# A change to a kernel

A Trainium2 kernel in raw Bass. Each change is traced through the code before it is run; then its result is given, and at the end why.

## The inputs

From the reference program:

~~~python
D_MODEL = 2048
BATCH = 1
SEQ = 256
DEPTH = 1
D_FF = 5632
CONV_WIDTH = 1024
CONV_K = 3
N_HEADS = 16
N_KV = 4
GROUP = N_HEADS // N_KV
HEAD_DIM = 64
ATTN_WIDTH = N_HEADS * HEAD_DIM
MIX_WIDTH = CONV_WIDTH + ATTN_WIDTH
KV_WIDTH = N_KV * HEAD_DIM
CMP_BLOCK = 32
CMP_STRIDE = 16
CMP_HIDDEN = 256
SLC_BLOCK = 64
SLC_TOPK = 16
N_LOCAL = 2
WINDOW = 512
Q_BLOCK = 128
N_GATES = 3
ROPE_THETA = 10000.0
EPS = 1e-6
NEG = -1e30
FORCE = 1e9
IN_WIDTH = 3 * CONV_WIDTH + ATTN_WIDTH + 6 * KV_WIDTH + N_GATES * N_HEADS
kernel_name = "hybrid_conv_nsa_macaron"
_drawn_inputs = setup_inputs
def setup_inputs(seed: int = 0) -> dict:
    key = jax.random.key(seed)
    ks = jax.random.split(key, 24)
    f32 = jnp.float32
    nrm = lambda k, shape, scale: (jax.random.normal(k, shape, f32) * scale)
    gain = lambda k, n: 1.0 + 0.02 * jax.random.normal(k, (DEPTH, n), f32)
    L = DEPTH
    return {
        "x": jax.random.normal(ks[0], (BATCH, SEQ, D_MODEL), f32),
        "ffn1_norm": gain(ks[1], D_MODEL),
        "ffn1_wg": nrm(ks[2], (L, D_MODEL, D_FF), D_MODEL ** -0.5),
        "ffn1_wu": nrm(ks[3], (L, D_MODEL, D_FF), D_MODEL ** -0.5),
        "ffn1_wd": nrm(ks[4], (L, D_FF, D_MODEL), D_FF ** -0.5),
        "mix_norm": gain(ks[5], D_MODEL),
        "w_in": nrm(ks[6], (L, D_MODEL, IN_WIDTH), D_MODEL ** -0.5),
        "conv_w": nrm(ks[7], (L, CONV_K, CONV_WIDTH), CONV_K ** -0.5),
        "cmp_k_w1": nrm(ks[8], (L, CMP_BLOCK, HEAD_DIM, CMP_HIDDEN), (CMP_BLOCK * HEAD_DIM) ** -0.5),
        "cmp_k_w2": nrm(ks[9], (L, CMP_HIDDEN, HEAD_DIM), CMP_HIDDEN ** -0.5),
        "cmp_k_pe": nrm(ks[10], (L, CMP_BLOCK, HEAD_DIM), 0.1),
        "cmp_v_w1": nrm(ks[11], (L, CMP_BLOCK, HEAD_DIM, CMP_HIDDEN), (CMP_BLOCK * HEAD_DIM) ** -0.5),
        "cmp_v_w2": nrm(ks[12], (L, CMP_HIDDEN, HEAD_DIM), CMP_HIDDEN ** -0.5),
        "cmp_v_pe": nrm(ks[13], (L, CMP_BLOCK, HEAD_DIM), 0.1),
        "conv_out_norm": gain(ks[14], CONV_WIDTH),
        "attn_out_norm": gain(ks[15], ATTN_WIDTH),
        "w_out": nrm(ks[16], (L, MIX_WIDTH, D_MODEL), MIX_WIDTH ** -0.5),
        "ffn2_norm": gain(ks[17], D_MODEL),
        "ffn2_wg": nrm(ks[18], (L, D_MODEL, D_FF), D_MODEL ** -0.5),
        "ffn2_wu": nrm(ks[19], (L, D_MODEL, D_FF), D_MODEL ** -0.5),
        "ffn2_wd": nrm(ks[20], (L, D_FF, D_MODEL), D_FF ** -0.5),
        "final_norm": 1.0 + 0.02 * jax.random.normal(ks[21], (D_MODEL,), f32),
    }
def setup_inputs(seed=0):
    import zlib
    import numpy as np
    out = dict(_drawn_inputs(seed))
    spreads = {}
    factors = {'ffn1_norm': 5.03,
     'cmp_k_pe': 5.458,
     'conv_out_norm': 5.827,
     'attn_out_norm': 5.85,
     'ffn2_norm': 8.0,
     'final_norm': 2.747}
    for name, (base, spread) in spreads.items():
        noise = np.random.default_rng([zlib.crc32(name.encode()), seed]).standard_normal(out[name].shape)
        drawn = base * np.exp(spread * noise) if base else spread * noise
        out[name] = __import__('jax').numpy.asarray(drawn.astype(out[name].dtype))
    for name, factor in factors.items():
        out[name] = (out[name] * factor).astype(out[name].dtype)
    return out
~~~

## The kernel

This version passes the check below. Parts that the changes do not touch are left out, as marked.

~~~python
import concourse.bass as bass
from concourse import mybir
from contextlib import ExitStack
F32 = mybir.dt.float32
F32R = mybir.dt.float32r
BF16 = mybir.dt.bfloat16
ALU = mybir.AluOpType
ACT = mybir.ActivationFunctionType
AX = mybir.AxisListType
P = 128
TOK = 256
NT = TOK // P
DM = 2048
FF = 5632
CH = 512
KD = DM // P
KF = FF // P
NFC = FF // CH
NDC = DM // CH
GK = 2
SLOTS = 4
# ... lines 22 to 24 left out
CMP_BLOCK, CMP_STRIDE, CMP_HID = 32, 16, 256
# ... lines 26 to 31 left out
JD = KD // GK
JF = KF // GK
JH = CT // GK
FFN_GROUPS = 2 * NFC * JD + NDC * JF
# ... lines 36 to 59 stand in the diff
def chunk_slot(n):
    return CHUNK_SLOTS * n + (len(down_job(0)) if n >= PART0[1] else 0)
def down_slot(part, h=0):
    return chunk_slot(PART0[part] + PARTN[part] - 1) + CHUNK_SLOTS + h * HALF[part]
def left_end(part, h):
    return max(p for p, (kind, _) in enumerate(DOWN[part][h]) if kind in (LEFT, PAIR2)) + 1
# ... lines 66 to 77 stand in the diff
            jobs.append(("down", part, h))
    return slots, jobs
PAIR_SLOTS, PAIR_JOBS = pairs()
def pair_no(f, c):
    return f * len(PAIR_SLOTS) + PAIR_SLOTS.index(c - FFN0[f])
def job_no(f, key):
    return f * len(PAIR_JOBS) + PAIR_JOBS.index(key)
def quad_no(f, n):
    part = int(n >= PART0[1])
    q = n - PART0[part]
    return f * sum(QUADS) + part * QUADS[0] + q if q < QUADS[part] else None
R_FFN1B, R_CONV, R_ATT, R_FFN2B = range(4)
def resid(stage, n):
    return NT * (stage * NDC + n + 1)
# ... lines 92 to 110 left out
MIX_ORDER = mixer_order()
AT = {key: MIX0 + n for n, key in enumerate(MIX_ORDER)}
FFN0 = [0, MIX0 + len(MIX_ORDER)]
# ... lines 114 to 123 left out
    return max(c for (jb, _), c in AT.items() if jb == job) + 1
# ... lines 125 to 128 left out
CONV_K_ORDER = [2, 3, 0, 1]
# ... lines 130 to 132 left out
RS_FFN1, RS_MIX, RS_CONV, RS_ATT, RS_FFN2, RS_FINAL = range(6)
# ... lines 134 to 146 left out
def mixer_banks():
# ... lines 148 to 164 left out
    first = {4: 2 * NDC, 5: 2 * NDC, 6: 0, 7: 0}
    seen, table = dict(first), {}
    for key, bank in uses:
        table[key] = (bank, seen[bank])
        seen[bank] += 1
    return table, extra, seen
def count(c, i=None, per=0):
    return c if i is None else i * per + c
def build_program(nc, a, out):
    USE, EXTRA, seen = mixer_banks()
    X_USE = {4: (0, NDC, seen[4]), 5: (0, NDC, seen[5])}
    def operand_use(which, b, n):
        return X_USE[4 + b][which] + n
    rows = lambda w: w.rearrange("(k p) n -> p k n", p=P)
    wg = [rows(a["ffn1_wg"][0]), rows(a["ffn2_wg"][0])]
    wu = [rows(a["ffn1_wu"][0]), rows(a["ffn2_wu"][0])]
# ... lines 181 to 188 left out
    at = [(nc.sbuf_base + 63) // 64 * 64]
# ... lines 190 to 213 left out
    w_hi = sb("w_hi", [P, SLOTS, GK, CH], F32R)
    w_lo = sb("w_lo", [P, SLOTS, GK, CH], F32R)
    h_at = at[0]
    hT_hi = sb("hT_hi", [P, KD, TOK], F32R)
    hT_lo = sb("hT_lo", [P, KD, TOK], F32R)
    zone = at[0]
    at[0] = h_at
    g_fin = sb("g_fin", [P, DM])
    at[0] = h_at + 4 * KD * TOK
    y_fin = sb("y_fin", [P, NT, DM])
    at[0] = zone
# ... lines 225 to 232 left out
    hs_hi = sb("hs_hi", [P, 2, 4, P], F32R)
    hs_at = at[0]
    hs_lo = sb("hs_lo", [P, 2, 4, P], F32R)
# ... lines 236 to 239 left out
    at[0] = wt_at
    wt = sb("wt", [P, 4, CH])
    at[0] = gs_at
    gs = sb("gs", [P, QUADS[0], 4, P])
    at[0] = hs_at
    hs = sb("hs", [P, 2, 4, P])
    at[0] = zone
# ... lines 247 to 277 left out
    at[0] = x_at
    q_st = sb("q_st", [P, HEADS // 2, 2, TOK], F32R)
    at[0] = kv_at
    v_st = sb("v_st", [P, NT, 2, KV, 2, HD], F32R)
    at[0] = blk_at
    p_kvc = sb("p_kvc", [P, NT, CH])
    at[0] = blk_at
    blk_st = sb("blk_st", [P, KD, 2, 2, KV * NCP], F32R)
    at[0] = blk_at
    aT_hi = sb("aT_hi", [P, CT, TOK], F32R)
    aT_lo = sb("aT_lo", [P, CT, TOK], F32R)
    at[0] = k_at
    ycT_hi = sb("ycT_hi", [P, CT, TOK], F32R)
    ycT_lo = sb("ycT_lo", [P, CT, TOK], F32R)
    at[0] = prob_at
# ... lines 293 to 295 left out
    at[0] = prob_at
    k_rot = sb("k_rot", [P, NT, 2, KV * HD])
    at[0] = prob_at + 8 * CONV
    qT = sb("qT", [P, 8, TOK])
    at[0] = prob_at
    att_sq = sb("att_sq", [P, CT, TOK])
    at[0] = u_at
# ... lines 303 to 308 left out
    at[0] = top
# ... lines 310 to 318 left out
    with ctx:
        ps = ctx.enter_context(nc.psum_tensor("ps", [P, 8, CH], F32))
# ... lines 321 to 324 left out
        group_done = sem("group_done")
# ... lines 326 to 341 left out
        vecs_ready = sem("vecs_ready")
        full = {b: sem(f"bank_full{b}") for b in (4, 5, 6, 7)}
        free = {b: sem(f"bank_free{b}") for b in (4, 5, 6, 7)}
        operand_hi = sem("operand_hi")
# ... lines 346 to 348 left out
        rs_done = sem("rs_done")
# ... lines 350 to 356 left out
        resid_done = sem("resid_done")
# ... lines 358 to 361 left out
        hs_full = sem("hs_full")
# ... lines 363 to 366 left out
        hs_lo_ready = sem("hs_lo_ready")
# ... lines 368 to 371 left out
        prod_d = sem("prod_d")
        prod_e = sem("prod_e")
        prod_f = sem("prod_f")
        prod1_copied = sem("prod1_copied")
        prod_free = sem("prod_free")
        prod_used = sem("prod_used")
        gate_added = sem("gate_added")
# ... lines 379 to 443 left out
        PROD1, PROD6, PROD5, PROD7 = 4, 5, 6, 7
        block = ctx.enter_context(nc.Block())
        @block.sync
        def _(sp):
            def load(c, src, i=None, per=0, halves=None):
                if c >= SLOTS:
                    sp.wait_ge(lo_ready, count(c - SLOTS + 1, i, per))
                s = c % SLOTS
                if halves is None:
                    sp.dma_start(raw[:, s, :, :], src).then_inc(landed[s], 16)
                else:
                    sp.dma_start(raw[:, s, :, 0:CMP_HID], halves[0]).then_inc(landed[s], 16)
                    sp.dma_start(raw[:, s, :, CMP_HID:CH], halves[1]).then_inc(landed[s], 16)
            def load_x(n):
                lo = n * CH
                if n == 0:
                    lo = CH // 2
                    sp.dma_start(x[:, :, 0:lo], x_in[:, :, 0:lo]).then_inc(x_half_landed, 16)
                    sp.dma_start(raw[:, 0, 0, :], wg[0][:, 0, 0:CH]).then_inc(w_half_landed, 16)
# ... lines 463 to 477 stand in the diff
                    c = c0 + chunk_slot(first)
                    with sp.Fori(0, chunks) as i:
                        for p, (kind, q) in enumerate(CHUNK):
                            w = wg[f] if kind in (GATE, PAIR) else wu[f]
                            load(c + p, w[:, GK * q:GK * q + GK, bass.ds(i * CH + first * CH, CH)], i, CHUNK_SLOTS)
                    c = c0 + down_slot(part)
                    for g, (h, p, kind, q) in enumerate(down_job(part)):
                        n = 2 * h + (kind in (RIGHT, PAIR2))
                        if f == part == 1 and h == 0 and kind == RIGHT and q == 0:
                            sp.wait_ge(group_done, c)
# ... lines 488 to 491 left out
            for (job, j), c in AT.items():
                if c in PARK_AT:
                    n, t = divmod(PARK_AT.index(c), NT)
                    cols = slice(n * CH, n * CH + CH)
                    sp.wait_ge(resid_done, resid(R_FFN1B, n))
                    sp.dma_start(x_parked[:, t, cols], x[:, t, cols]).then_inc(x_stored, 16)
                if c in BACK_AT:
                    n, t = divmod(BACK_AT.index(c), NT)
                    cols = slice(n * CH, n * CH + CH)
                    bank, u = USE["QK", NT * HEADS - 1]
                    sp.wait_ge(full[bank], u + 1)
                    sp.dma_start(x[:, t, cols], x_parked[:, t, cols]).then_inc(x_back[n], 16)
# ... lines 504 to 513 left out
            for t in range(NT):
                for q in range(2):
                    sp.wait_ge(final_dve, 2 * t + q + 1)
                    cols = slice(q * CH, (q + 1) * CH)
# ... lines 518 to 520 left out
        def _(pool):
# ... lines 522 to 585 left out
        def _(pe):
            mm = nc.tensor.matmul
            def group(c, i, per, hi, lo, k, banks, first, last, tiles=range(NT), signal=group_done, opened=(), skip=False):
                pe.wait_ge(lo_ready, count(c + 1, i, per))
                s = c % SLOTS
                for kk in range(GK):
                    for t, bank in enumerate(banks):
# ... lines 593 to 595 left out
                        x_hi = hi[:, k + kk, t * P:t * P + P]
                        x_lo = lo[:, k + kk, t * P:t * P + P]
                        begin = first and kk == 0 and t not in opened
                        mm(o, x_hi, w_hi[:, s, kk, :], start=begin, stop=False, skip_group_check=skip)
                        mm(o, x_hi, w_lo[:, s, kk, :], start=False, stop=False, skip_group_check=skip)
                        ins = mm(o, x_lo, w_hi[:, s, kk, :], start=False, stop=last and kk == GK - 1,
# ... lines 602 to 608 stand in the diff
                w = lambda u, kk: (w_hi[:, s + u, kk, :], w_lo[:, s + u, kk, :])
                d = lambda n: (wt_hi[:, n, :], wt_lo[:, n, :])
                def product(bank, left, right, start=False, stop=False):
                    o, (x_hi, x_lo), (y_hi, y_lo) = ps[:, bank, :], left, right
                    mm(o, x_hi, y_hi, start=start, stop=False, skip_group_check=True)
                    mm(o, x_hi, y_lo, start=False, stop=False, skip_group_check=True)
                    return mm(o, x_lo, y_hi, start=False, stop=stop, skip_group_check=True)
                no = pair_no(f, c)
                pe.wait_ge(lo_ready, count(c + 1, i, CHUNK_SLOTS))
                if first and job:
                    pe.wait_ge(prod_free, count(job, i, 1))
                product(PROD1, x(0, 0), w(0, 0), first, last)
# ... lines 621 to 629 stand in the diff
            def compressed_group(c, j):
                pe.wait_ge(lo_ready, c + 1)
                s = c % SLOTS
                for kk in range(GK):
                    for v in range(2):
                        o = ps[:, 4 + v, 0:CMP_HID]
                        b = blk_st[:, GK * j + kk, v, :, :].rearrange("p s n -> p (s n)")
                        cols = slice(v * CMP_HID, (v + 1) * CMP_HID)
                        mm(o, b, w_hi[:, s, kk, cols], start=j == 0 and kk == 0, stop=False)
                        ins = mm(o, b, w_lo[:, s, kk, cols], start=False, stop=j == JD - 1 and kk == GK - 1)
                ins.then_inc(group_done, 1)
            def job(c, n, hi, lo, pair, i=None, per=0, after={}, before={}, ends=True, start=0):
                for j in range(start, n):
                    for f in before.get(j, ()):
                        f()
                    group(c + j, i, per, hi, lo, GK * j, [2 * pair, 2 * pair + 1], j == 0, ends and j == n - 1)
                    for f in after.get(j, ()):
                        f()
            def to_bank(bank, n, i=None, per=0):
                if n:
                    pe.wait_ge(free[bank], count(n, i, per))
# ... lines 651 to 654 left out
            def x_transposes(which, n):
                if which == 0:
                    pe.wait_ge(x_landed[n], 16)
                else:
                    pe.wait_ge(resid_done, resid(R_FFN1B if which == 1 else R_ATT, n))
                    if which == 1 and n < 2:
                        pe.wait_ge(prod_free, job_no(0, ("down", 1, n)) + 1)
# ... lines 662 to 669 left out
            def first_transposes():
                pe.wait_ge(gains_landed, 16)
                pe.transpose(ps[:, 6, 0:KD], vec_rows[0:KD, :], consts[0:KD, 0:KD]).then_inc(vecs_full, 1)
# ... lines 673 to 678 left out
            def first_group():
                for kk in range(GK):
                    if kk == 0:
                        pe.wait_ge(first_lo, 2)
                    else:
                        pe.wait_ge(free[4], 1)
# ... lines 685 to 693 stand in the diff
            def vector_transposes():
                pe.wait_ge(small_landed, 16 * 10)
                pe.transpose(ps[:, 7, 0:NVEC], vec_rows[0:NVEC, :], consts[0:NVEC, 0:NVEC]).then_inc(vecs_full, 1)
            def warm_up(n):
                for _ in range(WARM[n]):
                    ins = mm(ps[:, 7, :], junk[:, 0:P], junk[:, 0:CH], start=True, stop=True)
                ins.then_inc(warm_done, 1)
                pe.wait_ge(warm_done, n + 1)
# ... lines 702 to 725 stand in the diff
                        pe.wait_ge(left_read, 4 * (2 * f + 1))
                    else:
                        pe.wait_ge(silu_done, count(2 * (NFC * f + n), i, 2))
                    for p, (kind, q) in enumerate(CHUNK):
                        if p == PAIRS_AT[0]:
                            if n == PART0[1]:
                                pe.wait_ge(right_read, NT * (2 * f + 2))
                            else:
                                pe.wait_ge(gu_done, count(2 * (NFC * f + n), i, 2))
# ... lines 735 to 741 left out
                def down(part):
# ... lines 743 to 749 left out
                    for g, (h, p, kind, q) in enumerate(order):
# ... lines 751 to 754 left out
                        if p == at_[h][0]:
                            if h and part == 0:
                                pe.wait_ge(right_read, NT * (2 * f + 1))
                            elif h:
                                pe.wait_ge(resid_done, resid(R_FFN2B if f else R_FFN1B, 1))
                                if f == 0:
                                    for b in range(2):
                                        pe.wait_ge(free[4 + b], operand_use(1, b, 0) + 1)
# ... lines 763 to 770 left out
                        elif kind in (LEFT, RIGHT):
                            group(c + g, None, 0, guT_hi, guT_lo, GK * q, [2 * kind, 2 * kind + 1], q == 0,
                                  kind == RIGHT and p == HALF[part] - 1, opened=(0,) if kind == RIGHT else (),
                                  skip=True)
# ... lines 775 to 964 left out
            def mixer():
# ... lines 966 to 994 left out
                for (job, j), c in AT.items():
# ... lines 996 to 1013 left out
                    else:
# ... lines 1015 to 1025 left out
                        hi, lo, k = (ycT_hi, ycT_lo, CONV_K_ORDER[j]) if n < NDC else (aT_hi, aT_lo, j)
# ... lines 1027 to 1036 left out
        def _(act):
# ... lines 1038 to 1045 left out
            def vectors():
# ... lines 1047 to 1049 left out
            def hi(c, i=None, per=0):
# ... lines 1051 to 1061 left out
            def job(c, n, i=None, per=0, after={}, start=0):
                for j in range(start, n):
                    hi(c + j, i, per)
                    for f in after.get(j, ()):
                        f()
# ... lines 1067 to 1074 left out
            def x_operand(which, n, b=None):
                vec0 = (V_FFN1, V_MIX, V_FFN2)[which]
                for b in range(2) if b is None else (b,):
                    scaled_operand(hT_hi, 4 * n + 2 * b, vec0, [(4 + b, operand_use(which, b, n))])
# ... lines 1079 to 1085 left out
            def x_square(phase, n, resid):
                square(phase, n, lambda: act.wait_ge(resid_done, resid))
            def root(phase):
                act.wait_ge(var_done, phase + 1)
                act.activation(var[:, phase, :], var[:, phase, :], ACT.Sqrt).then_inc(root_done, 1)
            def wt_high(f, c, half, i=None):
                act.wait_ge((t1_ready, t_ready)[half], count(pair_no(f, c) + 1, i, PAIRS))
                act.activation(wt_hi[:, 2 * half:2 * half + 2, :], wt[:, 2 * half:2 * half + 2, :],
                               ACT.Copy).then_inc(t_hi_ready, 1)
            def hi_pair2(c, i=None):
                s = c % SLOTS
                act.wait_ge(landed[s], landed_value(c, i, CHUNK_SLOTS))
                act.wait_ge(group_done, count(c - SLOTS + 1, i, CHUNK_SLOTS))
                act.activation(w_hi[:, s, 1, :], raw[:, s, 1, :], ACT.Copy).then_inc(hi_ready, 1)
            def slot(f, c, kind, i=None):
                if kind == PAIR2:
                    hi_pair2(c, i)
                    wt_high(f, c - 1, 1, i)
                else:
                    hi(c, i, CHUNK_SLOTS)
                    if kind == PAIR:
                        wt_high(f, c, 0, i)
            def product1_copy(f, key, last, i=None):
                job = job_no(f, key)
# ... lines 1110 to 1128 stand in the diff
                act.wait_ge(gu_moved, count(16 * QB * QB * (NFC * f + n + 1), i, 16 * QB * QB))
                part = int(n >= PART0[1])
                k = 4 * (n - PART0[part])
                dst = guT_hi[:, k:k + 4, :] if i is None else guT_hi[:, bass.ds(i * 4 + k, 4), :]
                act.activation(dst.rearrange("p k (g s) -> p k g s", s=SQ),
                               gu_raw[:, :, :, :].rearrange("p t a (k s) -> p k (t a) s", s=SQ),
                               ACT.Copy).then_inc(gu_hi, 1)
            def gs_high(n, quad, i=None):
                q = n - PART0[int(n >= PART0[1])]
                if quad is not None:
# ... lines 1139 to 1141 left out
                    act.activation(dst, src, ACT.Copy).then_inc(gs_hi_ready, 1)
            def ffn(f):
                c = FFN0[f]
                phase = RS_FFN2 if f else RS_FFN1
                if f == 0:
# ... lines 1147 to 1149 left out
                            act.wait_ge(x_half_landed, 16)
                            act.wait_ge(warm_done, 2)
                    sq = [lambda n=n: square(RS_FFN1, n, lambda: x_ready(n)) for n in range(NDC)]
# ... lines 1153 to 1169 stand in the diff
                            if p == 13:
                                gs_high(n - 1, quad_no(f, n - 1), i)
                        if n == PART0[1] and p == 0:
# ... lines 1173 to 1206 left out
            def projected(jb):
# ... lines 1208 to 1214 left out
                for t in range(NT):
# ... lines 1216 to 1223 left out
                    else:
                        buf, half = {KC: (p_kvc, 0), CC_UP: (p_cc, 0), CH_UP: (p_h, 1), CB_UP: (p_b, 1),
# ... lines 1226 to 1468 left out
        def _(dve):
# ... lines 1470 to 1475 left out
            stt = nc.vector.scalar_tensor_tensor
            def lo(c, i=None, per=0):
# ... lines 1478 to 1490 left out
            def job(c, n, i=None, per=0, after={}, start=0):
                for j in range(start, n):
                    lo(c + j, i, per)
                    for f in after.get(j, ()):
                        f()
# ... lines 1496 to 1505 left out
            def x_operand(which, n, b=None):
                vec0 = (V_FFN1, V_MIX, V_FFN2)[which]
                for b in range(2) if b is None else (b,):
                    scaled_operand(hT_hi, hT_lo, 4 * n + 2 * b, vec0, (4 + b,), OP_X[which] + 2 * n + b)
            def variance(phase, width, ssq_count, cols=NDC):
                dve.wait_ge(ssq_done, ssq_count)
                if cols > 1:
                    seq(nc.vector.tensor_reduce(var[:, phase, :], ssq[:, phase, :, 0:cols], axis=AX.X, op=ALU.add))
                    src = var[:, phase, :]
                else:
                    src = ssq[:, phase, :, 0]
                nc.vector.tensor_scalar(var[:, phase, :], src, 1.0 / width, EPS, ALU.mult,
                                        ALU.add).then_inc(var_done, 1)
            def inverse_root(phase):
                dve.wait_ge(root_done, phase + 1)
                nc.vector.reciprocal(rs[:, phase, :], var[:, phase, :]).then_inc(rs_done, 1)
                dve.wait_ge(rs_done, phase + 1)
            def weight_sums(f, c, i=None):
                s, no = c % SLOTS, pair_no(f, c)
                for u in range(2):
                    dve.wait_ge(landed[s + u], landed_value(c + u, i, CHUNK_SLOTS))
                if no:
                    dve.wait_ge(pair_done, count(no, i, PAIRS))
                w = raw[:, s:s + 2, :, :].rearrange("p u k n -> p (u k) n")
                tt(wt[:, T1:T3 + 1, :], w[:, 2, :].unsqueeze(1).to_broadcast([P, 2, CH]), w[:, 0::3, :],
                   ALU.subtract).then_inc(t1_ready, 1)
                dve.wait_ge(t1_ready, count(no + 1, i, PAIRS))
                tt(wt[:, T2, :], w[:, 3, :], wt[:, T1, :], ALU.subtract).then_inc(t2_ready, 1)
                dve.wait_ge(t2_ready, count(no + 1, i, PAIRS))
                tt(wt[:, T4, :], w[:, 1, :], wt[:, T2, :], ALU.subtract).then_inc(t_ready, 1)
# ... lines 1536 to 1540 left out
            def slot(f, c, kind, next_kind, i=None):
                if kind == PAIR2:
                    s = c % SLOTS
                    dve.wait_ge(hi_ready, count(c + 1, i, CHUNK_SLOTS))
                    tt(w_lo[:, s, 1, :], raw[:, s, 1, :], w_hi[:, s, 1, :].bitcast(F32),
                       ALU.subtract).then_inc(lo_ready, 1)
                    wt_low(f, c - 1, 1, i)
                else:
                    lo(c, i, CHUNK_SLOTS)
                    if kind == PAIR:
                        wt_low(f, c, 0, i)
# ... lines 1552 to 1558 stand in the diff
                block_ = lambda t, kk: h[:, :, kk, t * P:t * P + P]
                o = lambda n: hs[:, :, n - 1, :]
                tt(o(1), block_(1, 0), block_(1, 1), ALU.add).then_inc(hs1_ready, 1)
                tt(o(3), block_(1, 0), block_(0, 0), ALU.subtract)
                dve.wait_ge(hs1_ready, f + 1)
                tt(o(2), o(1), block_(0, 0), ALU.subtract).then_inc(hs2_ready, 1)
                dve.wait_ge(hs2_ready, f + 1)
                tt(o(4), block_(0, 1), o(2), ALU.subtract).then_inc(hs_ready, 1)
            def hs_low(f):
                dve.wait_ge(hs_hi_ready, f + 1)
                tt(hs_lo[:, :, :, :], hs[:, :, :, :], hs_hi[:, :, :, :].bitcast(F32),
# ... lines 1570 to 1590 stand in the diff
                tt(ps[:, 2:4, :], ps[:, 2:4, :], z[:, :, :], ALU.add).then_inc(prod_used, 1)
                dve.wait_ge(prod_used, count(job_no(f, n) + 1, i, 1))
            def left_residual(f, part, h, step):
                key = ("down", part, h)
                job = job_no(f, key)
# ... lines 1596 to 1602 stand in the diff
                    dve.wait_ge(group_done, FFN0[f] + down_slot(part, h) + left_end(part, h))
                    dve.wait_ge(prod1_copied, job + 1)
                    for t in range(NT):
                        stt(out=x[:, t, cols], in0=ps[:, t, :], scalar=0.5, in1=x[:, t, cols], op0=ALU.mult,
                            op1=ALU.add).then_inc(left_read, 1)
# ... lines 1608 to 1622 stand in the diff
                    stt(out=right, in0=z[:, :, :], scalar=0.5, in1=right, op0=ALU.mult,
                        op1=ALU.add).then_inc(prod_used, 1)
                    dve.wait_ge(prod_used, job + 1)
                    if part == 1:
                        dve.sem_inc(resid_done, NT)
            def right_residual(f, h):
                dve.wait_ge(group_done, FFN0[f] + down_slot(0, h) + HALF[0])
                cols = slice((2 * h + 1) * CH, (2 * h + 2) * CH)
                for t in range(NT):
                    stt(out=x[:, t, cols], in0=ps[:, 2 + t, :], scalar=0.5, in1=x[:, t, cols], op0=ALU.mult,
# ... lines 1633 to 1640 stand in the diff
                        in1=gu[:, t, :], op0=ALU.mult, op1=ALU.mult).then_inc(gu_done, 1)
            def gs_parts(n, i):
                q = n - PART0[int(n >= PART0[1])]
                return [b[:, q, :, :] if i is None else b[:, bass.ds(i + q, 1), :, :].rearrange(
                    "p q s t -> p (q s) t") for b in (gs_lo, gs, gs_hi)]
            def gu_sums(f, n, quad, i=None):
                if quad is not None:
                    dve.wait_ge(gu_moved, count(16 * QB * QB * (NFC * f + n + 1), i, 16 * QB * QB))
                    _, buf, _ = gs_parts(n, i)
# ... lines 1650 to 1657 left out
            def gu_operand(f, n, quad, i=None):
                dve.wait_ge(gu_hi, count(NFC * f + n + 1, i, 1))
# ... lines 1660 to 1664 left out
                if quad is not None:
                    dve.wait_ge(gs_hi_ready, count(quad + 1, i, 1))
                    low, buf, high = gs_parts(n, i)
                    ins = tt(low, buf, high.bitcast(F32), ALU.subtract)
                ins.then_inc(gu_lo, 1)
            def gu_transpose(f, n, i=None):
                dve.wait_ge(gu_done, count(2 * (NFC * f + n + 1), i, 2))
# ... lines 1672 to 1675 left out
            def residual(n, done, pair, scale):
                dve.wait_ge(group_done, done)
                for t in range(NT):
                    xs = x[:, t, n * CH:n * CH + CH]
                    stt(out=xs, in0=ps[:, 2 * pair + t, :], scalar=scale(t), in1=xs,
                        op0=ALU.mult, op1=ALU.add).then_inc(resid_done, 1)
            half = lambda t: 0.5
            def final_gains(n):
                dve.wait_ge(g_fin_landed, 16)
                dve.wait_ge(resid_done, resid(R_FFN2B, n))
                for t in range(NT):
                    cols = slice(n * CH, n * CH + CH)
                    tt(y_fin[:, t, cols], x[:, t, cols], g_fin[:, cols], ALU.mult).then_inc(xg_ready, 1)
            def ffn(f):
                c = FFN0[f]
                if f == 0:
# ... lines 1692 to 1706 stand in the diff
                        slot(f, c + p, kind, CHUNK[p + 1][0] if p + 1 < len(CHUNK) else None, i)
                        if n == PART0[1]:
                            if p in TURN_STEPS:
                                left_residual(f, 0, 1, TURN_STEPS.index(p))
# ... lines 1711 to 1719 stand in the diff
                            if p == 12:
                                gu_sums(f, n - 1, quad_no(f, n - 1), i)
                            if p == 13:
# ... lines 1723 to 1728 stand in the diff
                    order = down_job(part)
                    steps_at = left_steps(part)
                    for g, (h, p, kind, _) in enumerate(order):
# ... lines 1732 to 1734 left out
                            up(f, n_last)
                        if g == 3:
                            gu_transpose(f, n_last)
# ... lines 1738 to 1744 stand in the diff
                            if g == HALF[1] + 2:
                                residual(1, FFN0[f] + down_slot(1, 1), 1, half)
                            if f == 0 and g == X0_AT + 4:
# ... lines 1748 to 2166 left out
~~~

## The check

Each version is built for the chip and then run in the instruction-level simulator with its race detector on. The run must end, and the outputs must be finite and agree with the reference within bounds. A version can fail by a data race, a semaphore race, a deadlock, NaN or inf, wrong values, a read of memory that it has not written, or a refusal by the build. The simulator fills memory that was never written with NaN and refuses most reads of bytes that still belong to an earlier tile. The race detector takes semaphore waits and drains, with what follows from them, as order. Queue order serves between TensorE's matmuls and transposes, except in the row-tile case below; on another engine it does not order a compute instruction's write after an earlier compute instruction's read, whatever the distance. It also counts as data races, when nothing orders them, two engines on one PSUM bank and 32-partition quadrant, reads included; two matmuls from different row tiles of one tiling mode into one bank and quadrant; and two Pool instructions in which different Q7 cores both read or both write the same 16 partitions, the cores being counted from each operand's start partition. A wait on an engine's compute instruction covers its earlier compute instructions. Most reads of SBUF or PSUM bytes last written under another tensor's name are refused, padding included.

## Change 1, to the kernel above

~~~diff
--- before.py
+++ after.py
@@ -36,24 +36,27 @@
 PART0 = [0, 6]
 PARTN = [6, 5]
 CHUNK_SLOTS = 2 * JD
-QUADS = [3, 2]
+QUADS = [4, 3]
 GATE, UP, PAIR, PAIR2 = range(4)
-FIRST = [(GATE, j) for j in range(JD)] + [(UP, j) for j in range(JD)]
-CHUNK = [(GATE, 0), (GATE, 1), (GATE, 2), (GATE, 3), (GATE, 4), (PAIR, 6), (PAIR2, 6), (GATE, 5),
-         (UP, 0), (UP, 1), (PAIR, 7), (PAIR2, 7), (UP, 2), (UP, 3), (UP, 4), (UP, 5)]
-H_QUAD = {6: 0, 7: 1}
+FIRST = [(GATE, 0), (GATE, 1), (UP, 0), (UP, 1), (GATE, 4), (GATE, 5), (UP, 4), (UP, 5),
+         (PAIR, 2), (PAIR2, 2), (GATE, 6), (GATE, 7), (PAIR, 3), (PAIR2, 3), (UP, 6), (UP, 7)]
+CHUNK = [(GATE, 0), (GATE, 1), (GATE, 4), (GATE, 5), (GATE, 6), (PAIR, 2), (PAIR2, 2), (GATE, 7),
+         (UP, 0), (UP, 1), (PAIR, 3), (PAIR2, 3), (UP, 4), (UP, 5), (UP, 6), (UP, 7)]
+H_QUAD = {2: 0, 3: 1}
+FIRST_PAIRS = [p for p, (kind, _) in enumerate(FIRST) if kind == PAIR]
 PAIRS_AT = [p for p, (kind, _) in enumerate(CHUNK) if kind == PAIR]
 PAIRS = len(PAIRS_AT)
 LEFT, RIGHT = GATE, UP
-HALF0 = [(LEFT, 0), (LEFT, 2), (LEFT, 4), (LEFT, 6), (LEFT, 7), (LEFT, 8), (PAIR, 1), (PAIR2, 1),
-         (LEFT, 9), (RIGHT, 0), (RIGHT, 2), (RIGHT, 4), (RIGHT, 6), (PAIR, 3), (PAIR2, 3), (RIGHT, 7),
-         (LEFT, 10), (LEFT, 11), (RIGHT, 8), (RIGHT, 9), (PAIR, 5), (PAIR2, 5), (RIGHT, 10), (RIGHT, 11)]
+HALF0 = [(LEFT, 0), (LEFT, 2), (LEFT, 4), (LEFT, 6), (LEFT, 8), (PAIR, 1), (PAIR2, 1), (LEFT, 9),
+         (RIGHT, 0), (RIGHT, 2), (PAIR, 3), (PAIR2, 3), (RIGHT, 4), (RIGHT, 6), (PAIR, 5), (PAIR2, 5),
+         (RIGHT, 8), (LEFT, 10), (LEFT, 11), (RIGHT, 9), (PAIR, 7), (PAIR2, 7), (RIGHT, 10), (RIGHT, 11)]
 DOWN = [[HALF0, HALF0],
-        [[(LEFT, 0), (LEFT, 2), (LEFT, 4), (LEFT, 5), (LEFT, 6), (LEFT, 7), (PAIR, 1), (PAIR2, 1),
-          (RIGHT, 0), (RIGHT, 2), (RIGHT, 4), (RIGHT, 5), (LEFT, 8), (LEFT, 9), (PAIR, 3), (PAIR2, 3),
+        [[(LEFT, 0), (LEFT, 2), (LEFT, 4), (LEFT, 6), (LEFT, 7), (PAIR, 1), (PAIR2, 1), (RIGHT, 0),
+          (RIGHT, 2), (RIGHT, 4), (PAIR, 3), (PAIR2, 3), (LEFT, 8), (LEFT, 9), (PAIR, 5), (PAIR2, 5),
           (RIGHT, 6), (RIGHT, 7), (RIGHT, 8), (RIGHT, 9)],
-         [(LEFT, 0), (LEFT, 2), (LEFT, 3), (LEFT, 4), (LEFT, 5), (LEFT, 6), (LEFT, 7), (LEFT, 8),
-          (LEFT, 9), (PAIR, 1), (PAIR2, 1)] + [(RIGHT, q) for q in (0, 2, 3, 4, 5, 6, 7, 8, 9)]]]
+         [(LEFT, 0), (LEFT, 2), (LEFT, 4), (LEFT, 5), (LEFT, 6), (LEFT, 7), (LEFT, 8), (LEFT, 9),
+          (PAIR, 1), (PAIR2, 1), (RIGHT, 0), (RIGHT, 2), (PAIR, 3), (PAIR2, 3)]
+         + [(RIGHT, q) for q in (4, 5, 6, 7, 8, 9)]]]
 HALF = [len(DOWN[part][0]) for part in range(2)]
 def down_job(part):
     return [(h, p, kind, q) for h in range(NDC // 2) for p, (kind, q) in enumerate(DOWN[part][h])]
@@ -66,12 +69,17 @@
 def last_pair(part, h):
     return max(p for p, (kind, _) in enumerate(DOWN[part][h]) if kind == PAIR)
 def left_steps(part):
-    return {h * HALF[part] + left_end(part, h) + 2 + k: (h, k) for h in range(NDC // 2) for k in range(5)}
+    table = {}
+    for h in range(NDC // 2):
+        for k in range(5):
+            at = h * HALF[part] + left_end(part, h) + 2 + k
+            table.setdefault(min(at, 2 * HALF[1] - 1) if part else at, []).append((h, k))
+    return table
 def pairs():
     slots, jobs = [], []
     for part in range(2):
-        for n in range(max(PART0[part], 1), PART0[part] + PARTN[part]):
-            slots += [chunk_slot(n) + p for p in PAIRS_AT]
+        for n in range(PART0[part], PART0[part] + PARTN[part]):
+            slots += [chunk_slot(n) + p for p in (PAIRS_AT if n else FIRST_PAIRS)]
             jobs.append(n)
         for h in range(NDC // 2):
             slots += [down_slot(part, h) + p for p, (kind, _) in enumerate(DOWN[part][h]) if kind == PAIR]
@@ -463,15 +471,14 @@
                 sp.dma_start(x[:, :, lo:n * CH + CH], x_in[:, :, lo:n * CH + CH]).then_inc(x_landed[n], 16)
             def ffn(f):
                 c0 = FFN0[f]
-                for j in range(JD):
-                    if f == 0 and j % 2 == 0:
-                        load_x(j // 2)
-                    if f == 0 and j == 0:
+                for p, (kind, q) in enumerate(FIRST):
+                    if f == 0 and p % 2 == 0 and p < 2 * NDC:
+                        load_x(p // 2)
+                    if f == 0 and p == 0:
                         sp.dma_start(raw[:, 0, 1, :], wg[0][:, 1, 0:CH]).then_inc(landed[0], 16)
                     else:
-                        load(c0 + j, wg[f][:, GK * j:GK * j + GK, 0:CH])
-                for j in range(JD):
-                    load(c0 + JD + j, wu[f][:, GK * j:GK * j + GK, 0:CH])
+                        w = wg[f] if kind in (GATE, PAIR) else wu[f]
+                        load(c0 + p, w[:, GK * q:GK * q + GK, 0:CH])
                 for part in range(2):
                     first = max(PART0[part], 1)
                     chunks = PART0[part] + PARTN[part] - first
@@ -602,7 +609,7 @@
                                  skip_group_check=skip)
                 if signal is not None:
                     ins.then_inc(signal, 1)
-            def seven_products(f, c, hi, lo, k, s_hi, s_lo, job, first, last, i=None):
+            def seven_products(f, c, hi, lo, k, s_hi, s_lo, job, first, last, i=None, opens=None, hold=None):
                 s = c % SLOTS
                 x = lambda kk, t: (hi[:, k + kk, t * P:t * P + P], lo[:, k + kk, t * P:t * P + P])
                 sm = lambda n: (s_hi[:, n - 1, :], s_lo[:, n - 1, :])
@@ -621,9 +628,11 @@
                 product(0, x(1, 0), w(0, 1), stop=last).then_inc(group_done, 1)
                 pe.wait_ge(t_lo_ready, count(2 * no + 1, i, 2 * PAIRS))
                 product(PROD5, sm(1), d(T1), first, last)
+                if hold is not None:
+                    hold()
                 product(PROD7, sm(3), d(T3), first, last)
                 pe.wait_ge(lo_ready, count(c + 2, i, CHUNK_SLOTS))
-                product(2, sm(4), w(1, 1), start=first).then_inc(group_done, 1)
+                product(2, sm(4), w(1, 1), start=first if opens is None else opens).then_inc(group_done, 1)
                 pe.wait_ge(t_lo_ready, count(2 * no + 2, i, 2 * PAIRS))
                 product(PROD6, sm(2), d(T2), first, last)
                 product(1, x(1, 1), d(T4), stop=last).then_inc(pair_done, 1)
@@ -685,9 +694,10 @@
                         pe.wait_ge(lo_ready, 1)
                     for t in range(NT):
                         x_hi, x_lo = hT_hi[:, kk, t * P:t * P + P], hT_lo[:, kk, t * P:t * P + P]
-                        mm(ps[:, t, :], x_hi, w_hi[:, 0, kk, :], start=kk == 0, stop=False)
-                        mm(ps[:, t, :], x_hi, w_lo[:, 0, kk, :], start=False, stop=False)
-                        ins = mm(ps[:, t, :], x_lo, w_hi[:, 0, kk, :], start=False, stop=False)
+                        o = ps[:, t, :]
+                        mm(o, x_hi, w_hi[:, 0, kk, :], start=kk == 0, stop=False, skip_group_check=True)
+                        mm(o, x_hi, w_lo[:, 0, kk, :], start=False, stop=False, skip_group_check=True)
+                        ins = mm(o, x_lo, w_hi[:, 0, kk, :], start=False, stop=False, skip_group_check=True)
                 ins.then_inc(group_done, 1)
             def x_operand(which, j):
                 pe.wait_ge(free[4 + j % 2], operand_use(which, j % 2, j // 2) + 1)
@@ -702,24 +712,39 @@
             def ffn(f):
                 which = 0 if f == 0 else 2
                 c = FFN0[f]
-                before = {j: [lambda j=j: x_operand(which, j)] for j in range(JD)}
                 if f == 0:
                     first_transposes()
                     x_transposes(0, 0)
                     warm_up(1)
                     first_group()
                     x_transposes(0, 1)
-                    after = {2 * n - 2: [lambda n=n: x_transposes(0, n)] for n in range(2, NDC)}
-                else:
-                    after = {3: [lambda: x_transposes(2, NDC - 1)]}
-                job(c, JD, hT_hi, hT_lo, 0, after=after, before=before, start=1 if f == 0 else 0)
-                job(c + JD, JD, hT_hi, hT_lo, 1, after={2: [vector_transposes]} if f == 0 else {})
-                if f == 0:
-                    pe.wait_ge(vecs_ready, 2)
-                else:
-                    for bank in (6, 7):
-                        pe.wait_ge(free[bank], seen[bank])
-                pe.wait_ge(hs_lo_ready, f + 1)
+                ready = set()
+                for p, (kind, q) in enumerate(FIRST):
+                    if kind in (GATE, UP) and q not in ready:
+                        x_operand(which, q)
+                        ready.add(q)
+                    if f == 1 and p == 2:
+                        pe.wait_ge(resid_done, resid(R_ATT, NDC - 1))
+                    if p == FIRST_PAIRS[0]:
+                        pe.wait_ge(hs_lo_ready, f + 1)
+                        for b in range(2):
+                            pe.wait_ge(free[4 + b], operand_use(which, b, NDC - 1) + 1)
+                            if f == 1:
+                                pe.wait_ge(free[6 + b], seen[6 + b])
+                    if kind == PAIR:
+                        first = p == FIRST_PAIRS[0]
+                        seven_products(f, c + p, hT_hi, hT_lo, GK * q, hs_hi[:, H_QUAD[q], :, :],
+                                       hs_lo[:, H_QUAD[q], :, :], job_no(f, 0), first, not first, opens=False,
+                                       hold=(lambda: pe.wait_ge(vecs_ready, 2)) if f == 0 and first else None)
+                    elif kind in (GATE, UP) and (f or p):
+                        group(c + p, None, 0, hT_hi, hT_lo, GK * q, [2 * kind, 2 * kind + 1], q == 0,
+                              p == len(FIRST) - 1, skip=True)
+                    if f == 0 and p in (2, 4):
+                        x_transposes(0, p // 2 + 1)
+                    if f == 0 and p == 7:
+                        vector_transposes()
+                    if f == 1 and p == 3:
+                        x_transposes(2, NDC - 1)
                 def chunk(n, i=None):
                     c = FFN0[f] + chunk_slot(n)
                     if n == PART0[1]:
@@ -1110,19 +1135,17 @@
                 act.wait_ge(pair_done, count(pair_no(f, last) + 1, i, PAIRS))
                 if job:
                     act.wait_ge(prod_used, count(job, i, 1))
-                act.activation(z[:, 1, :], ps[:, PROD1, :], ACT.Copy).then_inc(prod1_copied, 1)
+                act.activation(z[:, 0, :], ps[:, PROD1, :], ACT.Copy).then_inc(prod1_copied, 1)
             def hs_high(f):
                 act.wait_ge(hs_ready, f + 1)
                 act.activation(hs_hi[:, :, :, :], hs[:, :, :, :], ACT.Copy).then_inc(hs_hi_ready, 1)
-            def silu(f, n, i=None):
-                if n:
-                    act.wait_ge(gate_added, count((NFC - 1) * f + n, i, 1))
+            def silu(f, n, i=None, tiles=range(NT)):
+                if n == 0:
+                    act.wait_ge(rs_done, (RS_FFN2 if f else RS_FFN1) + 1)
                 else:
-                    act.wait_ge(group_done, FFN0[f] + JD)
-                    act.wait_ge(rs_done, (RS_FFN2 if f else RS_FFN1) + 1)
-                if n:
                     act.wait_ge(gu_squares, count(NFC * f + n, i, 1))
-                for t in range(NT):
+                for t in tiles:
+                    act.wait_ge(gate_added, count(2 * (NFC * f + n) + t + 1, i, 2))
                     act.activation(gu[:, t, :], ps[:, t, :], ACT.Silu,
                                    scale=rs[:, RS_FFN2 if f else RS_FFN1, t:t + 1]).then_inc(silu_done, 1)
             def gu_operand(f, n, i=None):
@@ -1153,17 +1176,25 @@
                     op = [lambda n=n: x_operand(0, n) for n in range(NDC)]
                     first_operands()
                     x_operand(0, 0, 1)
-                    after = {1: [sq[0]], 2: [op[1]], 3: [sq[1]], 4: [op[2]],
-                             5: [sq[2]], 6: [op[3], sq[3]], 7: [lambda: root(RS_FFN1)]}
+                    after = {1: [sq[0]], 2: [op[1]], 3: [sq[1]], 4: [op[2], lambda: hs_high(0)],
+                             5: [sq[2]], 6: [op[3], sq[3]], 7: [lambda: root(RS_FFN1)], 10: [vectors]}
                 else:
-                    after = {2: [lambda: x_square(RS_FFN2, NDC - 1, resid(R_ATT, NDC - 1))], 5: [lambda: x_operand(2, NDC - 1)],
-                             6: [lambda: root(RS_FFN2)]}
-                job(c, JD, after=after, start=1 if f == 0 else 0)
-                job(c + JD, JD, after={2: [lambda: silu(f, 0)], 3: [lambda: hs_high(f)], 6: [vectors] if f == 0 else []})
+                    after = {2: [lambda: x_square(RS_FFN2, NDC - 1, resid(R_ATT, NDC - 1))], 3: [lambda: hs_high(1)],
+                             5: [lambda: x_operand(2, NDC - 1)], 6: [lambda: root(RS_FFN2)]}
+                for p, (kind, _) in enumerate(FIRST):
+                    if f or p:
+                        slot(f, c + p, kind)
+                    for g in after.get(p, ()):
+                        g()
                 def chunk(n, i=None):
                     c = FFN0[f] + chunk_slot(n)
                     for p, (kind, _) in enumerate(CHUNK):
                         slot(f, c + p, kind, i)
+                        if n == 1 and p == 0:
+                            product1_copy(f, 0, FFN0[f] + FIRST_PAIRS[-1])
+                            silu(f, 0, tiles=(0,))
+                        if n == 1 and p == 1:
+                            silu(f, 0, tiles=(1,))
                         if n != PART0[1]:
                             if p == 12:
                                 gu_operand(f, n - 1, i)
@@ -1552,7 +1583,9 @@
                 if next_kind == PAIR:
                     weight_sums(f, c + 1, i)
             def h_sums(f):
-                pick = lambda buf: buf[:, KD - 4:KD, :].rearrange("p (q r) t -> p q r t", q=2)
+                for b in range(2):
+                    dve.wait_ge(free[4 + b], operand_use(2 if f else 0, b, 1) + 1)
+                pick = lambda buf: buf[:, 4:8, :].rearrange("p (q r) t -> p q r t", q=2)
                 h = z[:, :, :].rearrange("p q (r t) -> p q r t", r=2)
                 tt(h, pick(hT_hi).bitcast(F32), pick(hT_lo).bitcast(F32), ALU.add).then_inc(hs_full, 1)
                 dve.wait_ge(hs_full, f + 1)
@@ -1570,21 +1603,20 @@
                    ALU.subtract).then_inc(hs_lo_ready, 1)
             def product_sums(f, key, i=None):
                 no = count(job_no(f, key) + 1, i, 1)
-                tt(z[:, 1, :], ps[:, PROD6, :], z[:, 1, :], ALU.add).then_inc(prod_d, 1)
+                tt(z[:, 0, :], ps[:, PROD6, :], z[:, 0, :], ALU.add).then_inc(prod_d, 1)
                 dve.wait_ge(prod_d, no)
-                tt(z[:, 0, :], ps[:, PROD5, :], z[:, 1, :], ALU.add).then_inc(prod_f, 1)
-                tt(z[:, 1, :], ps[:, PROD7, :], z[:, 1, :], ALU.add).then_inc(prod_e, 1)
+                tt(z[:, 1, :], ps[:, PROD7, :], z[:, 0, :], ALU.add).then_inc(prod_e, 1)
                 dve.wait_ge(prod_e, no)
-            def last_sum(f, key, i=None):
-                dve.wait_ge(prod_f, count(job_no(f, key) + 1, i, 1))
+            def right_sums(f, key, i=None):
+                no = count(job_no(f, key) + 1, i, 1)
+                tt(z[:, 0, :], ps[:, PROD5, :], z[:, 0, :], ALU.add).then_inc(prod_f, 1)
+                dve.wait_ge(prod_f, no)
                 tt(z[:, 1, :], ps[:, PROD7, :], z[:, 0, :], ALU.add).then_inc(prod_free, 1)
             def gate_products(f, n, i=None):
                 dve.wait_ge(prod1_copied, count(job_no(f, n) + 1, i, 1))
-                tt(ps[:, 0, :], ps[:, 0, :], z[:, 1, :], ALU.add)
+                tt(ps[:, 0, :], ps[:, 0, :], z[:, 0, :], ALU.add).then_inc(gate_added, 1)
                 product_sums(f, n, i)
                 tt(ps[:, 1, :], ps[:, 1, :], z[:, 1, :], ALU.add).then_inc(gate_added, 1)
-                dve.wait_ge(gate_added, count((NFC - 1) * f + n, i, 1))
-                last_sum(f, n, i)
             def up_products(f, n, i=None):
                 dve.wait_ge(group_done, count(FFN0[f] + chunk_slot(n) + CHUNK_SLOTS, i, CHUNK_SLOTS))
                 dve.wait_ge(prod_free, count(job_no(f, n) + 1, i, 1))
@@ -1596,7 +1628,7 @@
                 n, done = 2 * h, 2 * (2 * (2 * f + part) + h)
                 cols = slice(n * CH, n * CH + CH)
                 def add(t):
-                    stt(out=x[:, t, cols], in0=z[:, 1, :], scalar=0.5, in1=x[:, t, cols], op0=ALU.mult,
+                    stt(out=x[:, t, cols], in0=z[:, t, :], scalar=0.5, in1=x[:, t, cols], op0=ALU.mult,
                         op1=ALU.add).then_inc(left_added, 1)
                     dve.wait_ge(left_added, done + t + 1)
                 if step == 0:
@@ -1608,15 +1640,16 @@
                 elif step == 1:
                     dve.wait_ge(left_read, done + 2)
                     add(0)
-                    tt(z[:, 1, :], ps[:, PROD6, :], z[:, 1, :], ALU.add).then_inc(prod_d, 1)
+                    tt(z[:, 0, :], ps[:, PROD6, :], z[:, 0, :], ALU.add).then_inc(prod_d, 1)
                 elif step == 2:
                     dve.wait_ge(prod_d, job + 1)
-                    tt(z[:, 0, :], ps[:, PROD5, :], z[:, 1, :], ALU.add).then_inc(prod_f, 1)
-                    tt(z[:, 1, :], ps[:, PROD7, :], z[:, 1, :], ALU.add).then_inc(prod_e, 1)
+                    tt(z[:, 1, :], ps[:, PROD7, :], z[:, 0, :], ALU.add).then_inc(prod_e, 1)
+                    tt(z[:, 0, :], ps[:, PROD5, :], z[:, 0, :], ALU.add).then_inc(prod_f, 1)
                 elif step == 3:
                     dve.wait_ge(prod_e, job + 1)
                     add(1)
-                    last_sum(f, key)
+                    dve.wait_ge(prod_f, job + 1)
+                    tt(z[:, 1, :], ps[:, PROD7, :], z[:, 0, :], ALU.add).then_inc(prod_free, 1)
                 else:
                     dve.wait_ge(prod_free, job + 1)
                     right = x[:, :, n * CH + CH:n * CH + 2 * CH]
@@ -1633,8 +1666,6 @@
                         op1=ALU.add).then_inc(right_read, 1)
                 dve.wait_ge(right_read, NT * (2 * f + h + 1))
             def up(f, n, i=None):
-                if n == 0:
-                    dve.wait_ge(group_done, FFN0[f] + CHUNK_SLOTS)
                 dve.wait_ge(silu_done, count(2 * (NFC * f + n + 1), i, 2))
                 for t in range(NT):
                     stt(out=gu[:, t, :], in0=ps[:, 2 + t, :], scalar=rs[:, RS_FFN2 if f else RS_FFN1, t:t + 1],
@@ -1692,15 +1723,21 @@
                     first_operands()
                     x_operand(0, 0, 1)
                     op = [lambda n=n: x_operand(0, n) for n in range(NDC)]
-                    after = {2: [op[1]], 4: [op[2]],
+                    after = {2: [op[1]], 3: [lambda: h_sums(0)], 4: [op[2]], 5: [lambda: hs_low(0)],
                              6: [op[3], lambda: variance(RS_FFN1, DM, NDC)],
                              7: [lambda: inverse_root(RS_FFN1)]}
                 else:
-                    after = {1: [lambda: residual(NDC - 1, FFN0[1], 1, att_scale)],
-                             4: [lambda: variance(RS_FFN2, DM, 3 * NDC)],
+                    after = {1: [lambda: residual(NDC - 1, FFN0[1], 1, att_scale)], 2: [lambda: h_sums(1)],
+                             3: [lambda: hs_low(1)], 4: [lambda: variance(RS_FFN2, DM, 3 * NDC)],
                              5: [lambda: x_operand(2, NDC - 1)], 7: [lambda: inverse_root(RS_FFN2)]}
-                job(c, JD, after=after, start=1 if f == 0 else 0)
-                job(c + JD, JD, after={2: [lambda: h_sums(f)], 4: [lambda: hs_low(f)]})
+                for p, (kind, _) in enumerate(FIRST):
+                    if f == 0 and p == 0:
+                        continue
+                    slot(f, c + p, kind, None)
+                    for g in after.get(p, ()):
+                        g()
+                    if p + 1 < len(FIRST) and FIRST[p + 1][0] == PAIR:
+                        weight_sums(f, c + p + 1)
                 def chunk(n, i=None):
                     c = FFN0[f] + chunk_slot(n)
                     for p, (kind, _) in enumerate(CHUNK):
@@ -1711,9 +1748,12 @@
                             if p == 4:
                                 right_residual(f, 1)
                         else:
+                            if n == 1 and p == 0:
+                                gate_products(f, 0)
+                            if n == 1 and p == 1:
+                                right_sums(f, 0)
                             if p == 2:
-                                if n > 1:
-                                    up_products(f, n - 1, i)
+                                up_products(f, n - 1, i)
                                 up(f, n - 1, i)
                             if p == 3:
                                 gu_transpose(f, n - 1, i)
@@ -1723,6 +1763,7 @@
                                 gu_operand(f, n - 1, quad_no(f, n - 1), i)
                         if p == 14:
                             gate_products(f, n, i)
+                            right_sums(f, n, i)
                 def down(part):
                     c = FFN0[f] + down_slot(part)
                     n_last = PART0[part] + PARTN[part] - 1
@@ -1738,7 +1779,8 @@
                         if g == (12 if part == 0 else 10):
                             gu_operand(f, n_last, None)
                         if g in steps_at:
-                            left_residual(f, part, *steps_at[g])
+                            for step in steps_at[g]:
+                                left_residual(f, part, *step)
                         if part == 0 and g == HALF[0] + 4:
                             right_residual(f, 0)
                         if part == 1:
~~~

### Trace

1. Hunks in order.
 - Tables: `QUADS` [4,3], reordered `FIRST`, `CHUNK`, `HALF0` and `DOWN`, `H_QUAD` {2:0,3:1}; `gs` buffers grow.
 - `left_steps` gives lists and clamps at 39 in part 1; `pairs()` adds job 0.
 - SP: first chunk loads by `FIRST`.
 - PE: `opens` and `hold` in `seven_products`; `skip_group_check` in `first_group`; new first-chunk loop.
 - ACT: `z[:, 0]` receives PROD1; `silu` waits `gate_added` per tile; `hs_high` and `vectors` move.
 - DVE: `h_sums` reads rows 4:8 with `free` waits; z halves swap; `right_sums` replaces `last_sum`; the first chunk runs through `slot`.

2. Table coverage. `FIRST` has GATE 0,1,4,5,6,7, the same UPs, and pairs 2 and 3: 12 + 4 = 16 slots. `CHUNK` matches. `HALF0` has 8 LEFT, 8 RIGHT and pairs 1,3,5,7: 24. Part 1 h=0 has 7 + 7 + 6 = 20, with pairs 1,3,5; h=1 has 8 + 8 + 4 = 20, with pairs 1,3. Each q from 0 to 11, or 0 to 9, is covered once per side. Pair q=2j+1 belongs to chunk j of the part, so four and three quads fit `QUADS`.

3. Does a pair ever start in slot 3, so that `raw[:, s:s + 2]` overruns? Bases are multiples of 4. Starts are 8,12 (s=0), 5,10 (1,2), 5,10,14,20 (1,2,2,0), then 5,10,14 and 28,32 (1,2,2,0,0). None is 3.

4. Counts. Jobs per FFN are now 0..5, two downs, 6..10, two downs: 15. `prod_used` gets one increment per job, from `up_products` or step 4, and `up_products` now runs for n=0. `prod_free` gets one per job from `right_sums` or step 3. `gate_added` gets two per chunk, matching `2 * (NFC * f + n) + t + 1`. Chunk 1 waits `prod_free` ≥ 1, and f=1 starts with 15. The totals agree.

5. First chunk, f=0, as the queues meet. PE p=2 is UP 0, then `x_transposes(0, 2)`. ACT and DVE run `op[1]` after p=2, `op[2]` after p=4 and `op[3]` after p=6. `h_sums(0)` after DVE p=3 waits `free` ≥ 2, covering rows 4 to 7. `hs_high(0)` follows ACT p=4 and `hs_low(0)` DVE p=5. PE p=4 needs `free[4]` ≥ 3, which `op[2]` can give: ACT slot 4 needs only `group_done` ≥ 1. PE p=8 waits `free` ≥ 4 and `hs_lo_ready` ≥ 1, both reachable.

6. Can `hold` deadlock? PE stops after PROD5 of p=8 until `vecs_ready` ≥ 2. ACT must finish p=10: slot 9 wants `group_done` ≥ 6, slot 10 wants 7, and groups 0..7 precede p=8. `vector_transposes` ran after p=7. DVE slot 9 and `weight_sums` need nothing beyond that. ACT therefore reaches `vectors`, and `weight_sums(12)` waits `pair_done` ≥ 1, which follows.

7. Is bank 6 written by PROD5 before `hold` while the gains in it are still read? The gains must be copied out before the scaled operands exist, and PE waited for four uses of `free[4]` and `free[5]`. The exact copy is left out, but that dependency precedes the write. Bank 7 is protected by `hold`; in f=1 both banks have `free[6 + b]` waits.

8. f=1: p=2 opens banks 2 and 3 while `residual(NDC - 1, ...)` reads them. `pe.wait_ge(resid_done, resid(R_ATT, NDC - 1))` stands before the group, and DVE supplies it after slot 1. `h_sums(1)` follows that residual, whose `group_done` wait covers earlier PE reads. ACT `x_square`, then `hs_high(1)`, then DVE `hs_low(1)` form no cycle.

9. PSUM opening. UP 0 opens banks 2 and 3 at p=2, so the first-chunk pairs pass `opens=False`; the `first_mm` clearing stated by the Trainium skill's "PSUM — Partial Sum Buffer" page would otherwise lose UP's sum. In `CHUNK` and `DOWN` the pair still precedes right-side q=0, so bank 2 opens with `start=first` and `opened=(0,)` is kept.

10. z arithmetic and hazards. z0=P1 adds to tile 0; z0=P6+P1; z1=P7+z0 adds to left tile 1; z0+=P5; z1=P7+z0. This yields the same sums as before. Is z1 overwritten in `right_sums` while `gate_added`'s second instruction still reads it? The removed `gate_added` wait looks dangerous, since the check does not take the Vector engine's queue order as ordering a write after an earlier read. However, `dve.wait_ge(prod_f, no)` waits on an instruction issued after that read, so it covers it. In step 3 `add(1)` waits `left_added`. `prod_d`, `prod_e`, `prod_f` and `prod_free` cover the RAW links between these sums.
 - The in-place z0 updates also read z0. In `right_sums` the `prod_e` wait covers the earlier reader; in step 2 the z0 update follows an unwaited reader, the same in-place form as the replaced z1 update, elementwise over identical addresses.
 - ACT's write of z0 waits `prod_used`; for job 0 it follows `hs_ready`, which covers `h_sums`' reads.

11. Chunk 1: ACT p=0 copies PROD1 after the second pair; GATE slots ended at p=11 and that pair made the last adds to banks 0 and 1, so banks 0 and 1 are complete. DVE p=0 gives `gate_added` 1 and 2; ACT does tile 0 at p=0 and tile 1 at p=1; PE's `silu_done` ≥ 2 is met. DVE p=1 reads banks 6 and 7 while PE is stopped from them by `prod_free`. ACT reads bank 0 or 1 only after that tile's `gate_added`, when DVE has left that bank. The old `if n > 1` implies chunk 1 is peeled, so `n == 1` does not repeat under a loop register.

12. Down steps: part 0 `left_end` stays 22, steps at 24..28 and at the turn. Part 1 h=0 stays 16, steps 18..22, before `residual(1, ...)` at 22. h=1 gives 14, so 36,37,38,39,39; the list runs step 3 then 4 before the tail. Before the first h=1 pair, now g=28 rather than 29, PE waits for `x_operand(1, 0)`. DVE can reach g=31 there; `X0_AT` is left out.

13. Space: `gs` forms grow 6144 to 8192 bytes, about 4 KiB over two areas; the total cannot be formed. Loop splits by quad, and the scratch used by `square`, are left out.

14. Every printed hazard closes. The riskiest new access is the z1 write in `right_sums`, closed by the `prod_f` wait. What remains lies in unseen constants: `X0_AT`, the quad loop bounds and the memory layout. The forecast is a pass.

Verdict before the run: it passes the check (chance of passing: 72 in 100).

### Result

The version passed the check. It also gave the right result on a Trainium2 chip.

## Why change 1 passed

A near version failed with a data race:

~~~text
RaceCondition: Single-core race (core 0)
READ(hT_lo_66) without proper synchronization with prior op WRITE(hT_lo_66) which is DVE instruction #10, but this READ is only synchronized with DVE instructions through #7.
[cut]
~~~

From that version to this one:

~~~diff
--- before.py
+++ after.py
@@ -695,7 +695,8 @@
                     for t in range(NT):
                         x_hi, x_lo = hT_hi[:, kk, t * P:t * P + P], hT_lo[:, kk, t * P:t * P + P]
-                        mm(ps[:, t, :], x_hi, w_hi[:, 0, kk, :], start=kk == 0, stop=False)
-                        mm(ps[:, t, :], x_hi, w_lo[:, 0, kk, :], start=False, stop=False)
-                        ins = mm(ps[:, t, :], x_lo, w_hi[:, 0, kk, :], start=False, stop=False)
+                        o = ps[:, t, :]
+                        mm(o, x_hi, w_hi[:, 0, kk, :], start=kk == 0, stop=False, skip_group_check=True)
+                        mm(o, x_hi, w_lo[:, 0, kk, :], start=False, stop=False, skip_group_check=True)
+                        ins = mm(o, x_lo, w_hi[:, 0, kk, :], start=False, stop=False, skip_group_check=True)
                 ins.then_inc(group_done, 1)
             def x_operand(which, j):
@@ -1583,4 +1584,6 @@
                     weight_sums(f, c + 1, i)
             def h_sums(f):
+                for b in range(2):
+                    dve.wait_ge(free[4 + b], operand_use(2 if f else 0, b, 1) + 1)
                 pick = lambda buf: buf[:, 4:8, :].rearrange("p (q r) t -> p q r t", q=2)
                 h = z[:, :, :].rearrange("p q (r t) -> p q r t", r=2)
~~~

The place most easily broken is `h_sums`. It now runs after first-chunk slot 3 for f=0, and reads `hT_hi` and `hT_lo` rows 4 to 7. `x_operand(0, 1)`, run after slot 2, makes those rows: `4 * n + 2 * b` gives starts 4 and 6. Writer and reader of `hT_lo` are both on the Vector engine.

What keeps it right is `dve.wait_ge(free[4 + b], operand_use(2 if f else 0, b, 1) + 1)`. For f=0 both thresholds are 1 + 1 = 2. The increment itself is left out, but PE's own `x_operand` waits on the same semaphores before its matmuls read `hT_lo`, so it must stand for finished rows.

The near version lacks these two waits. Its message reports a READ of `hT_lo_66` ordered with DVE instructions only through #7, while DVE instruction #10 wrote it. The message does not name the reader, but the two runs single out `h_sums`: with its two waits the race is gone, and the other differing lines only name `ps[:, t, :]` as `o` and add `skip_group_check=True` to matmuls, which orders nothing.

The deciding rule is that DVE queue order does not make a read after a write safe. The Trainium skill's "VectorE" page says so for the chip. It also measured that one intervening DVE op removed the stale read, and slot 3 lies between here. The near version on a chip: not run.

The trace in hindsight. The forecast was right. Step 5 decided it: "`h_sums(0)` after DVE p=3 waits `free` ≥ 2, covering rows 4 to 7" is the wait the near version lacked, though step 14 ranked the z1 write in `right_sums` as riskiest.

Step 14 is false in "Every printed hazard closes". Two in-place z0 writes have no printed wait after an earlier z0 read: the first `tt` of `product_sums`, after the tile 0 add in `gate_products`, and the `prod_f` write in step 2 of `left_residual`. Step 10 closed the second by "the same in-place form" and omitted the first. The run reported neither; the printed rules do not say why.

Steps 7 and 12 rested partly on left-out lines, and step 13 left the space total open; the build fit and the run ended. The recounted numbers hold.

To carry over. When a change moves a Vector-engine reader close behind Vector-engine writes of the same rows, check for a semaphore wait whose threshold covers those writes, rather than counting on queue order.
